# A change to a kernel

A Trainium2 kernel in raw Bass. Each change is traced through the code before it is run; then its result is given, and at the end why.

## The inputs

From the reference program:

~~~python
D_MODEL = 1024
BATCH = 1
SEQ = 512
DEPTH = 1
DEC_BATCH = 8
DEC_SEQ = 4
PAST_LEN = 2048
PAGE_SIZE = 128
H_A = 8
NOPE_DIM = 64
ROPE_DIM = 32
V_DIM = 64
Q_LORA = 768
KV_LORA = 256
MLA_THETA = 10000.0
H_B = 8
HD_B = 64
ROT_B = HD_B // 4
ROPE_THETA = 500000.0
DILATIONS = ((128, 1), (512, 4), (2048, 16))
WIN_MAX = 2048
BAND_BLOCK = 128
Q_BLOCK = 128
D_FF = -(-8 * D_MODEL // (3 * 256)) * 256
PLE_DIM = 256
EPS = 1e-6
NEG_INF = -1e30
B_WIDTH = H_B * HD_B
_A_END = Q_LORA + KV_LORA + ROPE_DIM
SPLIT_POINTS = (Q_LORA, Q_LORA + KV_LORA, _A_END, _A_END + B_WIDTH, _A_END + 2 * B_WIDTH)
IN_WIDTH = _A_END + 3 * B_WIDTH
MIX_WIDTH = H_A * V_DIM + H_B * HD_B
kernel_name = 'hybrid_mla_dilated_swa_decoder_step'
_drawn_inputs = setup_inputs
def setup_inputs(seed: int = 0) -> dict:
    key = jax.random.key(seed)
    keys = list(jax.random.split(key, 40))
    f32 = jnp.float32
    def nrm(shape, scale=1.0):
        return jax.random.normal(keys.pop(), shape, f32) * scale
    def gain(n):
        return 1.0 + 0.05 * jax.random.normal(keys.pop(), (DEPTH, n), f32)
    def dense(i, o):
        return nrm((DEPTH, i, o), i ** -0.5)
    n_pages = PAST_LEN // PAGE_SIZE
    n_used = DEC_BATCH * n_pages
    n_pool = n_used + max(1, n_used // 4)
    win_buf = min(WIN_MAX, PAST_LEN)
    page_table = jax.random.permutation(keys.pop(), n_pool)[:n_used].reshape(DEC_BATCH, n_pages).astype(jnp.int32)
    return {
        'x_prompt': nrm((BATCH, SEQ, D_MODEL)),
        'x_sample': nrm((DEC_BATCH, DEC_SEQ, D_MODEL)),
        'cache_latent': nrm((DEPTH, n_pool, PAGE_SIZE, KV_LORA)),
        'cache_krope': nrm((DEPTH, n_pool, PAGE_SIZE, ROPE_DIM)),
        'cache_swa_k': nrm((DEPTH, DEC_BATCH, win_buf, H_B, HD_B)),
        'cache_swa_v': nrm((DEPTH, DEC_BATCH, win_buf, H_B, HD_B)),
        'page_table': page_table,
        'p_prompt': nrm((DEPTH, BATCH, SEQ, PLE_DIM)),
        'p_sample': nrm((DEPTH, DEC_BATCH, DEC_SEQ, PLE_DIM)),
        'g_attn': gain(D_MODEL),
        'w_in': dense(D_MODEL, IN_WIDTH),
        'g_qa': gain(Q_LORA),
        'w_qb': dense(Q_LORA, H_A * (NOPE_DIM + ROPE_DIM)),
        'g_kva': gain(KV_LORA),
        'w_kvb': dense(KV_LORA, H_A * (NOPE_DIM + V_DIM)),
        'g_qn': gain(NOPE_DIM),
        'g_qr': gain(ROPE_DIM),
        'g_kn': gain(NOPE_DIM),
        'g_kr': gain(ROPE_DIM),
        'g_qs': gain(HD_B),
        'g_ks': gain(HD_B),
        'g_oa': gain(H_A * V_DIM),
        'g_ob': gain(B_WIDTH),
        'w_o': dense(MIX_WIDTH, D_MODEL),
        'g_ffn': gain(D_MODEL),
        'w_gate': dense(D_MODEL, D_FF),
        'w_up': dense(D_MODEL, D_FF),
        'w_down': dense(D_FF, D_MODEL),
        'g_ple': gain(D_MODEL),
        'w_ple_gate': dense(D_MODEL, D_MODEL),
        'b_ple_gate': nrm((DEPTH, D_MODEL), 0.02),
        'w_ple_proj': dense(PLE_DIM, D_MODEL),
    }
def setup_inputs(seed=0):
    import zlib
    import numpy as np
    out = dict(_drawn_inputs(seed))
    spreads = {}
    factors = {'g_qr': 5.034, 'g_kn': 2.971, 'g_ple': 8.0, 'b_ple_gate': 52.78}
    for name, (base, spread) in spreads.items():
        noise = np.random.default_rng([zlib.crc32(name.encode()), seed]).standard_normal(out[name].shape)
        drawn = base * np.exp(spread * noise) if base else spread * noise
        out[name] = __import__('jax').numpy.asarray(drawn.astype(out[name].dtype))
    for name, factor in factors.items():
        out[name] = (out[name] * factor).astype(out[name].dtype)
    return out
~~~

## The kernel

This version passes the check below. Parts that the changes do not touch are left out, as marked.

~~~python
from contextlib import ExitStack
import concourse.bass as bass
from concourse import mybir
F32 = mybir.dt.float32
F32R = mybir.dt.float32r
I32 = mybir.dt.int32
ACT = mybir.ActivationFunctionType
ALU = mybir.AluOpType
AX = mybir.AxisListType
MAX_ALL = bass.bass_isa.ReduceOp.max
P = 128
D = 1024
KD = D // P
NP_ = 512
NB, NQ = 8, 4
NS = NB * NQ
T = NP_ + NS
HT = T // 2
H = 8
NOPE, ROPE, HQ = 64, 32, 96
QL, KVL = 768, 256
KQ, KC = QL // P, KVL // P
# ... lines 23 to 25 left out
HP = H // 2
# ... lines 27 to 30 left out
NEG = -1e30
# ... lines 32 to 35 left out
U_LAT, U_KR, U_QS, U_KS, U_VS, U_SP = 6, 8, 9, 13, 17, 23
# ... lines 37 to 51 left out
C_MA = 5 * P
Z_64, Z_32, Z_CQ, Z_LAT = (C_Z + 32 * i for i in range(4))
C_MB = C_MA + 512
C_CS = C_MB + 512
C_SS = C_CS + T
C_CQ = C_SS + T
# ... lines 58 to 64 stand in the diff
C_X = C_M8 + 8
C_E1 = C_X + 2 * P
C_E2 = C_E1 + 16
NC_ = C_E2 + 16
G_ATT, G_FFN, G_PLE, B_PLE, G_QA, G_KVA, G_QN, G_KN, G_QS, G_KS, G_OA, G_OB, G_EPS, G_QR, G_KR, G_EPS2, G_EPS3, NG = (
    0, 8, 16, 24, 32, 38, 40, 41, 42, 43, 44, 48, 52, 53, 54, 55, 56, 57)
# ... lines 71 to 77 left out
def build(nc, x, cst, gains, win, wqb, wk, wv, wkt, wo, wgu, wdn, wdn2, wpl, plt, pgt, pgl, ck, cv, pt,
          y, o_lat, o_kr, o_ks, o_vs, o_ck, o_cv):
    with ExitStack() as ctx:
# ... lines 81 to 104 left out
        QN, QR = aT[:, 0:HP, :], uT[:, U_SP:U_SP + 2, :]
# ... lines 106 to 113 left out
        kv1 = at("kv1", [P, H * T], o_b)
# ... lines 115 to 117 left out
        KN = kv2[:, 0:2048].rearrange("p (t n) -> p t n", n=512)
# ... lines 119 to 128 left out
        C = sb("C", [P, NC_])
        G = sb("G", [P, NG])
        wK = sb("wK", [P, KC, 512])
        wV = sb("wV", [P, KC, 512])
        sq = sb("sq", [P, 2, T])
        R = sb("R", [P, 2, T])
# ... lines 135 to 151 left out
        xs = sb("xs", [P, T])
# ... lines 153 to 163 left out
        ps = [ctx.enter_context(nc.psum_tensor(f"ps{i}", [P, 2, 512], F32)) for i in range(4)]
# ... lines 165 to 175 left out
        n_rc, n_bc = sem("norm_reciprocal"), sem("norm_spread")
        n_sq, n_squ, n_rt, n_out, n_rot, n_nc, n_rope = (sem(n) for n in (
# ... lines 178 to 204 left out
        def cm(off, rows=slice(0, P), n=P):
            return C[rows, off:off + n]
        FULL, MID = slice(0, P), slice(NOPE, HQ)
        groups = []
        def group(tiles, gain, n=None, z=None, w=T, rope=None, split=None, acc=False, nr=2, wcol=None, late=False):
            groups.append(dict(src=tiles, dst=tiles, rows=FULL, n=n, gain=gain, z=z, w=w, rope=rope, split=split, acc=acc,
                               nr=nr, wcol=wcol, late=late))
            return len(groups) - 1
# ... lines 213 to 216 left out
        g_kr = group([uT[:, U_KR, :]], G_KR, z=Z_32, rope=rope_a, nr=4, wcol=C_X)
        g_lat = group([uT[:, U_LAT + k, :] for k in range(KC)], G_KVA, z=Z_LAT, wcol=C_W + 2 * P)
        g_qs = [group([uT[:, U_QS + i, :]], G_QS, z=Z_64, rope=rope_b, wcol=C_W + i * P) for i in range(HP)]
        g_ks = [group([uT[:, U_KS + i, :]], G_KS, z=Z_64, rope=rope_b, wcol=C_W + (HP + i) * P) for i in range(HP)]
        g_cq = group([None] * KQ, None, z=Z_CQ, nr=0)
        g_qr = [group([QR[:, i, :]], G_QR, z=Z_32, rope=rope_a, nr=4, wcol=C_X + i * P) for i in range(2)]
        g_qn = [group([QN[:, i, :]], G_QN, z=Z_64, wcol=C_W + (HP + i) * P) for i in range(HP)]
        g_oa = group([aT[:, k, :] for k in range(HP)], G_OA, H * HD, split=(oHi, oLo))
        g_ob = group([aT[:, HP + k, :] for k in range(HP)], G_OB, H * HD, split=(oHi[:, HP:KD, :], oLo[:, HP:KD, :]))
        g_f = group([hT[:, k, :] for k in range(KD)], G_FFN, D, split=a_split, acc=True, late=True)
        g_p = group([hT[:, k, :] for k in range(KD)], G_PLE, D, split=a_split, acc=True, late=True)
        g_kn = [group([KN[:, i, :]], G_KN, z=Z_64, w=NP_, wcol=C_W + i * P) for i in range(HP)]
        packs = [[g_x], [g_kr, g_lat], g_qs + g_ks, [g_cq] + g_qr + g_qn, g_kn, [g_oa], [g_ob], [g_f], [g_p]]
        P_X, P_IN, P_S, P_QH, P_KH, P_OA, P_OB, P_F, P_P = range(len(packs))
        pack_of = {g: (p, t) for p, gs in enumerate(packs) for t, g in enumerate(gs)}
        roots = [P_IN, P_KH, P_S, P_QH, P_OA, P_OB, P_F, P_P]
        rt_no = {p: i + 1 for i, p in enumerate(roots)}
        sums_free = {P_IN: 0, P_KH: 0, P_S: rt_no[P_IN], P_QH: rt_no[P_S], P_OA: rt_no[P_QH],
# ... lines 235 to 241 stand in the diff
        rope_no = {g: i + 1 for i, g in enumerate(turning)}
        tiles_before = [sum(len(g["src"]) for g in groups[1:i]) for i in range(len(groups) + 1)]
        sums_before = [sum(1 if g["acc"] else len(g["src"]) for g in groups[1:i]) for i in range(len(groups) + 1)]
        accs_before = [sum(len(g["src"]) for g in groups[:i] if g["acc"]) for i in range(len(groups) + 1)]
        splits_before = [sum(len(g["src"]) for g in groups[:i] if g["split"]) for i in range(len(groups) + 1)]
        def spread_pair(g):
            return ps[3 - g_qn.index(g) % 2] if g in g_qn else ps[2] if g == g_qr[1] else ps[3]
        def rot_pair(g):
            return ps[g_qr.index(g)] if g in g_qr else ps[3]
        def row_of(g):
            p, t = pack_of[g]
            return sum(groups[x]["nr"] for x in packs[p][:t])
# ... lines 254 to 261 stand in the diff
            if k >= 2:
                nc.scalar.wait_ge(n_squ, k - 1)
            nc.scalar.activation(sq[:, k % 2, 0:q["w"]], q["src"][j], ACT.Square).then_inc(n_sq, 1)
        def norm_squares(g):
            for j in range(len(groups[g]["src"])):
                norm_square(g, j)
        def acc_square(g, j, m=0):
# ... lines 269 to 272 left out
            src = hT[:, bass.ds(m + j, 1), :].rearrange("p t n -> p (t n)")
            nc.scalar.activation(sq[:, j % 2, :], src, ACT.Square).then_inc(n_sq, 1)
        def acc_clear(g):
            nc.vector.memset(R[:, 1 - pack_of[g][0] % 2, :], 0.0).then_inc(n_clr, 1)
        def dve_accumulate(g, j, m=0):
            acc = R[:, 1 - pack_of[g][0] % 2, :]
            nc.vector.wait_ge(n_clr, [x for x in range(len(groups)) if groups[x]["acc"]].index(g) + 1)
            nc.vector.wait_ge(n_acc, m + (accs_before[g] + j))
            nc.vector.wait_ge(n_sq, m + (tiles_before[g] + j + 1))
            nc.vector.tensor_tensor(acc, sq[:, j % 2, :], acc, ALU.add).then_inc(n_acc, 1)
        def raw_hi(g, j):
            gc = groups[g]["gain"] + j
            if g == g_x:
                nc.scalar.wait_ge(s_x[j // 2], 16)
            nc.scalar.activation(aHi[:, j, :], hT[:, j, :], ACT.Copy, scale=G[:, gc:gc + 1]).then_inc(n_hi, 1)
        def raw_lo(g, j):
            gc = groups[g]["gain"] + j
            nc.vector.wait_ge(n_hi, splits_before[g] + j + 1)
            nc.vector.scalar_tensor_tensor(out=aLo[:, j, :], in0=hT[:, j, :], scalar=G[:, gc:gc + 1], in1=aHi[:, j, :].bitcast(F32),
                                           op0=ALU.mult, op1=ALU.subtract).then_inc(n_lo, 1)
        def norm_root(p):
            g, w, rows = packs[p][-1], groups[packs[p][-1]]["w"], sum_rows(p)
            if p == P_KH:
                nc.scalar.wait_ge(kn_s, HP)
            else:
                nc.scalar.wait_ge(n_squ, sums_before[g + 1])
            if p in root_free:
# ... lines 300 to 308 stand in the diff
                k = splits_before[g] + j
                nc.scalar.wait_ge(n_tmp, k + 1 - KD)
                nc.scalar.activation(q["split"][0][:, j, :], tmp[:, k % 2, :], ACT.Copy).then_inc(n_hi, 1)
        def sqrt_table():
            nc.scalar.activation(warm[:, :], G[:, G_EPS:G_EPS + 1], ACT.Sqrt)
        def act_norm_split(p, between=None):
            if not groups[packs[p][0]]["acc"]:
                norm_squares(packs[p][0])
# ... lines 317 to 319 left out
            act_hi(packs[p][0])
        def dve_lo(g, j):
            q = groups[g]
# ... lines 323 to 332 left out
            nc.vector.wait_ge(w_hi, i + (u + 1))
            nc.vector.tensor_tensor(wLo[:, u % 2, 0:width], ring[:, u % 2, 0:width], wHi[:, u % 2, 0:width].bitcast(F32),
                                    ALU.subtract).then_inc(w_lo, 1)
        def sum_ones(g):
            q, p = groups[g], pack_of[g][0]
            out = sum_rows(p)
# ... lines 339 to 353 stand in the diff
        def pe_norm(g):
            q, p = groups[g], pack_of[g][0]
            if q["acc"]:
                hw, out = q["w"] // 2, sum_rows(p)
                nc.tensor.wait_ge(n_rt, sums_free[p])
                nc.tensor.wait_ge(n_acc, accs_before[g + 1])
                for a in range(2):
                    last = nc.tensor.matmul(ps[2][out, a, 0:hw], sum_ones(g), R[:, 1 - p % 2, a * hw:(a + 1) * hw],
                                            start=True, stop=True)
                last.then_inc(n_squ, 1)
                return
            for j in range(len(q["src"])):
# ... lines 366 to 376 stand in the diff
            nc.tensor.wait_ge(n_out, out_no[g])
            for a in range(2):
                last = nc.tensor.matmul(rot_pair(g)[:, a, 0:HT], C[:, q["rope"][0]:q["rope"][0] + P],
                                        q["dst"][0][:, a * HT:(a + 1) * HT], start=True, stop=True)
            last.then_inc(n_rot, 1)
        def pool_cos(g):
            q = groups[g]
            nc.gpsimd.wait_ge(n_out, out_no[g])
            if rope_no[g] > 1:
                nc.gpsimd.wait_ge(n_rope, rope_no[g] - 1)
            nc.gpsimd.tensor_tensor(tmp[:, 0, :], q["dst"][0], C[:, q["rope"][1]:q["rope"][1] + T],
                                    ALU.mult).then_inc(n_nc, 1)
        chain = dict(base=0, n=0)
        def link(ins):
            chain["n"] += 1
            ins.then_inc(dve, 1)
# ... lines 393 to 400 stand in the diff
            halves = lambda x: x.rearrange("p (a n) -> p a n", a=2)
            if q["z"] is None:
                nc.vector.wait_ge(n_rc, rt_no[p])
            else:
                nc.vector.wait_ge(n_bc, spread_no[g])
            for j, (src, dst) in enumerate(zip(q["src"], q["dst"])):
                gc = q["gain"] + (j if len(q["src"]) > 1 else 0)
                if q["split"]:
# ... lines 409 to 411 left out
                    nc.vector.scalar_tensor_tensor(out=tmp[:, k % 2, :], in0=src, scalar=G[rows, gc:gc + 1], in1=R[rows, p % 2, 0:w],
# ... lines 413 to 418 left out
                last = nc.vector.scalar_tensor_tensor(out=halves(dst), in0=halves(src), scalar=G[rows, gc:gc + 1], in1=spread_pair(g)[rows, :, 0:w // 2],
                                                      op0=ALU.mult, op1=ALU.mult)
            if q["split"]:
                dve_lo(g, len(q["src"]) - 1)
# ... lines 423 to 426 left out
        def dve_rope(g):
            q, i = groups[g], rope_no[g]
# ... lines 429 to 431 left out
            nc.vector.tensor_tensor(tmp[:, 1, :].rearrange("p (a n) -> p a n", a=2), rot_pair(g)[:, :, 0:HT],
                                    C[:, q["rope"][2]:q["rope"][2] + T].rearrange("p (a n) -> p a n", a=2),
# ... lines 434 to 437 left out
        def dve_norm_split(p, between=None):
            dve_recip(p)
            dve_scale(packs[p][0], between)
        def mm3(u, cols, pair, rows, x, i=0, k0=0, nk=KD, kw=P, step=0, parts=None, mid=None):
            if i is not None:
                nc.tensor.wait_ge(w_lo, i + (u + 1))
            hi, lo = wHi[:, u % 2, :], wLo[:, u % 2, :]
            for k in range(nk):
                if step:
                    nc.tensor.wait_ge(parts or n_lo, step + k)
                c = slice((k0 + k) * kw, (k0 + k) * kw + cols)
                for z, (w, xx) in enumerate(((hi, x[0]), (hi, x[1]), (lo, x[0]))):
                    for a in range(2):
                        ins = nc.tensor.matmul(pair[rows, a, 0:HT], w[:, c], xx[:, k, a * HT:(a + 1) * HT],
# ... lines 452 to 455 left out
        def sp_weight(u, src, i=0):
            if u >= 2:
                nc.sync.wait_ge(w_lo, i + (u - 1))
            nc.sync.dma_start(ring[:, u % 2, 0:src.shape[-1]], src).then_inc(w_in_[u % 2], 16)
        def sp_weight_loop(u0, n, src):
            pairs = src.rearrange("(f j) p n -> j f p n", j=2)
# ... lines 462 to 466 left out
        def own(h):
            return slice((h % 2) * HD, (h % 2) * HD + HD)
# ... lines 469 to 481 left out
        def _(sp):
            sp.dma_start(G[:, :], gains).then_inc(s_g, 16)
# ... lines 484 to 488 left out
            sp.dma_start(C[:, 0:C_MA], cst[:, 0:C_MA]).then_inc(s_c, 16)
            sp.dma_start(C[:, C_MA:], cst[:, C_MA:]).then_inc(s_c2, 16)
# ... lines 491 to 521 left out
            sp.wait_ge(a_pv, 2 * H)
# ... lines 523 to 526 left out
            sp.wait_ge(a_pv, 4 * H)
            load_win_k(0)
            sp.wait_ge(a_o, H)
# ... lines 530 to 559 left out
        def _(pool):
# ... lines 561 to 572 left out
            pool.tensor_tensor(xs[:, :], hT[:, 0, :], hT[:, 0, :], ALU.mult).then_inc(x_acc, 1)
            for k in range(1, KD):
# ... lines 575 to 580 left out
                pool.tensor_tensor(xs[:, :], xs[:, :], tmp[:, k % 2, :], ALU.add).then_inc(x_acc, 1)
# ... lines 582 to 589 left out
            pool.wait_ge(n_rope, rope_no[g_ks[-1]])
# ... lines 591 to 607 left out
        def _(act):
# ... lines 609 to 614 left out
            def key_copy(n):
# ... lines 616 to 620 left out
                act.activation(QR[:, n % 2, 0:NP_], KN[:, n, :], ACT.Square).then_inc(kn_q, 1)
            def vs_copy(t):
# ... lines 623 to 625 left out
                act.activation(vB[:, t, :] if t < 4 else vNew[0:NS, :], ps[3][0:n, t % 2, :], ACT.Copy,
                               scale=rT[0:n, t:t + 1]).then_inc(vs_ev, 1)
            def x_root():
                act.wait_ge(x_mm, 1)
                act.activation(rT[:, 0:4], ps[3][:, 0, 496:500], ACT.Sqrt, scale=1.0 / D, bias=G[:, G_EPS:G_EPS + 1])
                act.activation(rT[0:NS, 4:5], ps[3][0:NS, 0, 500:501], ACT.Sqrt, scale=1.0 / D,
                               bias=G[0:NS, G_EPS:G_EPS + 1]).then_inc(x_rt, 1)
# ... lines 633 to 656 left out
            for d in range(D_CQ, NIN):
# ... lines 658 to 661 left out
                act.activation(sq[:, k % 2, :].rearrange("p (a n) -> p a n", a=2), ps[d % 2][:, :, 0:HT], ACT.Square).then_inc(n_sq, 1)
                act.activation(cqHi[:, j, :].rearrange("p (a n) -> p a n", a=2), ps[d % 2][:, :, 0:HT], ACT.Copy,
                               scale=G[:, G_QA + j:G_QA + j + 1]).then_inc(cq_hi, 1)
# ... lines 665 to 667 left out
            for h in range(NQT):
                act.wait_ge(w_used, W_QB + h + 1)
                act.activation((QR[:, h, :] if h < 2 else QN[:, h - 2, :]).rearrange("p (a n) -> p a n", a=2),
                               ps[(NIN + h) % 2][:, :, 0:HT], ACT.Copy).then_inc(qb_ev, 1)
# ... lines 672 to 683 left out
            act.wait_ge(n_rope, rope_no[g_ks[-1]])
# ... lines 685 to 688 left out
            act.activation(rkN[:, :], rkN[:, :], ACT.Sqrt, scale=1.0 / NOPE, bias=G[0:NS, G_EPS:G_EPS + 1]).then_inc(k_rt, 1)
# ... lines 690 to 721 left out
            def key_root(b):
                act.wait_ge(k_ss, (b + 1) * NPG)
                act.activation(ssq[:, b % 2, :], ssq[:, b % 2, :], ACT.Sqrt, scale=1.0 / NOPE,
                               bias=G[:, G_EPS:G_EPS + 1]).then_inc(k_rt, 1)
# ... lines 726 to 728 left out
            def win_exps(b):
                act.activation(E[:, S_WIN:], S[:, S_WIN:], ACT.Exp, bias=nm[:, 1:2], accum_out=den[:, 1:2]).then_inc(m_e, 1)
            def scaled(b):
# ... lines 732 to 735 left out
                act.activation(On[:, KVL:], ps[3][:, 1, :], ACT.Copy, scale=rec[:, 1:2]).then_inc(m_on, 1)
# ... lines 737 to 751 left out
            act.activation(aT[:, 0:HP, NP_:T], ps[0][:, 0, 0:HP * NS].rearrange("p (c n) -> p c n", c=HP), ACT.Copy).then_inc(oa_ev, 1)
# ... lines 753 to 756 left out
            norm_root(P_OA)
# ... lines 758 to 760 left out
            norm_root(P_OB)
# ... lines 762 to 771 left out
            def act_ffn(w0, wd, tiles, width, before, after):
                def gate_up(f, j, nxt):
# ... lines 774 to 779 left out
                    act.activation(dst, sq[:, j, :], ACT.Copy).then_inc(h_hi, 1)
# ... lines 781 to 816 left out
            def act_ple(m, j, more):
                act.wait_ge(pl_rs, m + (j + 1))
                act.activation(tmp[:, j, :], tmp[:, j, :], ACT.Sigmoid, bias=G[:, bass.ds(m + (B_PLE + j), 1)]).then_inc(pl_act, 1)
                if more:
                    act_weight(W_PL + j + 2, PL_WIDE, m)
            with act.Fori(0, KD - 2, 2) as m:
                for j in range(2):
                    act_ple(m, j, True)
            for j in range(2):
                act_ple(KD - 2, j, False)
        @block.tensor
# ... lines 828 to 839 stand in the diff
                for t in range(5):
                    n = P if t < 4 else NS
                    last = mm(ps[3][0:n, 0, 496 + t:497 + t], xs[:, t * P:t * P + n], C[:, C_ONE:C_ONE + 1], start=True, stop=True)
                last.then_inc(x_mm, 1)
            def in_tile(d):
                if d >= 2:
# ... lines 846 to 848 left out
                mm3(W_IN + d, P, ps[d % 2], FULL, a_split, step=1 if d == 0 else 0, mid=pe_mid.get(d)).then_inc(w_used, 1)
            def query(h):
# ... lines 851 to 855 left out
                mm3(W_QB + h, P, ps[d % 2], FULL, (cqHi, cqLo), nk=KQ, step=0 if h else 1, parts=cq_lo,
# ... lines 857 to 867 left out
            def keys(n):
                if n < 2:
                    pe.wait_ge(vs_ev, n + 4)
                    pe.wait_ge(n_out, out_no[g_lat])
                    pe.wait_ge(s_wk, 32)
                else:
                    pe.wait_ge(k_ev, n - 1)
                for k in range(KC):
                    last = mm(ps[3][:, (n + 1) % 2, :], wK[:, k, n * P:(n + 1) * P], uT[:, U_LAT + k, 0:NP_],
                              start=(k == 0), stop=(k == KC - 1))
# ... lines 878 to 887 stand in the diff
                pe.wait_ge(k_ev, HP)
                pe.wait_ge(n_out, out_no[g_kn[n]] - 1)
                pe_spread(g_kn[n])
            heads_b = g_qs + g_ks
            def b_spread(i):
                if i == 0:
                    pe.wait_ge(n_out, out_no[g_kn[-1]])
                elif i == 1:
                    pe.wait_ge(n_out, out_no[heads_b[0]])
# ... lines 897 to 899 left out
            def b_rot(i):
                if i + 1 < len(heads_b):
                    pe.wait_ge(n_out, out_no[heads_b[i + 1]])
# ... lines 903 to 909 left out
            def lat_spread():
                pe.wait_ge(n_out, out_no[g_kr])
                pe_spread(g_lat)
            def kr_rot():
                pe.wait_ge(n_out, out_no[g_lat])
# ... lines 915 to 922 left out
            pe_post = {1: each((pe.wait_ge, s_c, 16), (pe_sum, g_kr)), 2: each((pe_sum, g_lat, 0)), 3: each((x_sum, P_IN), (pe_sum, g_lat, 1)), 4: x_mean, 5: kr_spread, 6: lat_spread,
# ... lines 924 to 927 left out
                       12: each((pe_sum, g_ks[0]), (key_sum, 2), (key_sum, 3)),
                       13: each((pe_sum, g_ks[1]), (key_spread, 0)), 14: each((pe_sum, g_ks[2]), (key_spread, 2)),
                       15: each((x_sum, P_S), (pe_sum, g_ks[3]))}
            pe_post.update({16: each((pe_sum, g_cq, 0))})
            pe_post.update({17 + i: each((pe_sum, g_cq, 1 + i), (b_spread, 1 + i)) for i in range(5)})
            pe_post.update({22: each((pe_sum, g_qr[0]), (b_spread, 6)), 23: each((pe_sum, g_qr[1]), (b_spread, 7)),
                            24: each((pe_sum, g_qn[0])), 25: each((pe_sum, g_qn[1]))})
# ... lines 935 to 938 left out
            def values_of(t):
                n = P if t < 4 else NS
                out = ps[1][:, t, :] if t < 2 else ps[0][:, t - 2, :] if t < 4 else ps[3][0:NS, 0, :]
                for k in range(KC):
                    last = mm(out, uT[:, U_LAT + k, t * P:t * P + n], (wV if t < 4 else wK)[:, k, :],
                              start=(k == 0), stop=(k == KC - 1))
                last.then_inc(v_mm, 1)
            pe_sum(g_qn[2])
# ... lines 947 to 949 left out
            x_sum(P_QH)
            pe_sum(g_qn[3])
# ... lines 952 to 954 left out
            pe.wait_ge(n_rr, rope_no[g_ks[-1]])
            values_of(4)
            for k in range(KC):
                last = pe.transpose(ps[3][0:NS, 1, k * P:(k + 1) * P], uT[:, U_LAT + k, NP_:T], cm(C_ID))
# ... lines 959 to 968 left out
            pe.wait_ge(n_out, out_no[g_qn[0]])
            pe_spread(g_qn[2])
            pe.wait_ge(n_out, out_no[g_qn[1]])
            pe_spread(g_qn[3])
            pe.wait_ge(n_rope, len(turning))
            pe.wait_ge(n_out, out_no[g_qn[3]])
# ... lines 975 to 1092 left out
            def row_max(b):
# ... lines 1094 to 1097 left out
                mm(ps[2][:, 1, 0:8], cm(C_DH), mX[:, :, :].rearrange("p a n -> p (a n)"), start=True, stop=True).then_inc(m_mx, 1)
            def values(b):
# ... lines 1100 to 1114 left out
                mm(ps[2][:, 1, 8:10], cm(C_DH), den[:, :], start=True, stop=True).then_inc(m_dn, 1)
            def turned(b):
                pe.wait_ge(m_on, b + 1)
                for c in range(HP):
                    mm(ps[2][:, 1, 64 + c * 8:72 + c * 8], On[:, KVL + c * P:KVL + (c + 1) * P],
                       C[:, C_DH + c * 8:C_DH + (c + 1) * 8], start=True, stop=True)
                for c in range(KC):
                    last = mm(ps[2][:, 1, 128 + c * 32:160 + c * 32], On[:, c * P:(c + 1) * P], C[:, C_DH:C_DH + 32],
# ... lines 1123 to 1125 left out
            pe.wait_ge(a_o, H)
# ... lines 1127 to 1138 left out
            for h in range(H):
                r = slice((h % 2) * HD, (h % 2) * HD + HD)
                for c in range(KC):
                    last = mm(ps[0][r, 0, (h // 2) * NS:(h // 2 + 1) * NS], wV[:, c, h * HD:(h + 1) * HD], oAbs[:, c, h, :],
# ... lines 1143 to 1146 left out
            for m in range(KD):
                if m >= 2:
                    pe.wait_ge(wo_ev, m - 1)
                mm3(W_O + m, P, ps[m % 2], FULL, o_split, step=0 if m else splits_before[g_oa] + 1).then_inc(w_used, 1)
            def pe_ffn(w0, wd, tiles, before):
                def gate_up(f, j, step=0):
                    pe.wait_ge(gu_ev[j], f + before // 2)
                    for z in range(2):
                        if before and j == 0:
                            pe.wait_ge(dn_ev[z], KD // 2)
                        mm3(w0 + 2 * j + z, P, ps[2 * j + z], FULL, a_split, i=f * 4, step=0 if z else step).then_inc(w_used, 1)
                        if step and not z:
                            pe_norm(g_f)
                if not before:
                    gate_up(0, 0, splits_before[g_f] + 1)
                    pe.wait_ge(n_rt, rt_no[P_F])
# ... lines 1163 to 1166 left out
                def down(m, j, **ready):
                    mm3(wd + j, P, ps[j], FULL, (hidHi, hidLo), i=m * 2, nk=tiles, **ready).then_inc(w_used, 1)
# ... lines 1169 to 1177 left out
            def ple(m, j, step=0):
                pe.wait_ge(pl_ev[j], m)
                mm3(W_PL + j, P, ps[2 * j], FULL, a_split, i=m * 2, step=step)
# ... lines 1181 to 1183 left out
                mm3(W_PL + j, P, ps[2 * j + 1], FULL, (plHi, plLo), i=None, k0=KD, nk=2).then_inc(w_used, 1)
            ple(0, 0, splits_before[g_p] + 1)
            pe.wait_ge(n_rt, rt_no[P_P])
            ple(0, 1)
            with pe.Fori(1, KD // 2) as m:
                for j in range(2):
                    ple(m, j)
        @block.vector
# ... lines 1192 to 1197 stand in the diff
                raw_lo(g_x, j)
                if j == 1:
                    dve_weight(0, W_WIDE)
            dve_weight(1, W_WIDE)
            def x_recip():
                v.wait_ge(x_rt, 1)
                v.reciprocal(rT[:, 0:4], rT[:, 0:4])
                v.reciprocal(rT[0:NS, 4:5], rT[0:NS, 4:5]).then_inc(x_rc, 1)
            def key_scale(n):
                dve_scale(g_kn[n])
            def cq_rest(j):
                v.wait_ge(cq_hi, j + 1)
                v.scalar_tensor_tensor(out=cqLo[:, j, :].rearrange("p (a n) -> p a n", a=2), in0=ps[(D_CQ + j) % 2][:, :, 0:HT],
                                       scalar=G[:, G_QA + j:G_QA + j + 1],
                                       in1=cqHi[:, j, :].rearrange("p (a n) -> p a n", a=2).bitcast(F32),
                                       op0=ALU.mult, op1=ALU.subtract).then_inc(cq_lo, 1)
            heads_b = g_qs + g_ks
# ... lines 1215 to 1217 left out
            dve_post = {3: lambda: dve_recip(P_IN), 4: x_recip, 5: lambda: dve_scale(g_kr), 6: lambda: dve_scale(g_lat),
                        12: lambda: dve_recip(P_KH), 13: lambda: key_scale(0), 14: lambda: key_scale(2), 15: lambda: dve_recip(P_S)}
# ... lines 1220 to 1231 left out
            dve_recip(P_QH)
# ... lines 1233 to 1235 left out
            v.tensor_reduce(rkN[:, :], tmp[0:NS, 1, 0:512].rearrange("p (h d) -> p h d", h=H), AX.X, ALU.add).then_inc(kn_ss, 1)
            v.wait_ge(k_rt, 1)
            link(v.reciprocal(rkN[:, :], rkN[:, :]))
            dve_rope(g_qr[0])
            dve_scale(g_qn[0])
            dve_rope(g_qr[1])
            for g in g_qn[1:]:
                dve_scale(g)
            for n in range(len(units) + LAG_PV + 1):
# ... lines 1245 to 1250 left out
                if n == NEW:
                    v.wait_ge(p_new, 1)
                    pair = score_pair(N_PLACE)
                    bhq = lambda x: x.rearrange("p (b h q) -> p b h q", b=NB, h=H)
                    link(v.tensor_tensor(bhq(tN[:, 0, :]), bhq(pair[0:NS, 1, 0:256]),
                                         rkN[:, :].unsqueeze(1).unsqueeze(3).broadcast_to([NS, NB, H, NQ]), ALU.mult))
                    link(v.tensor_tensor(tN[:, 0, :], pair[0:NS, 1, 256:512], tN[:, 0, :], ALU.add))
                    v.scalar_tensor_tensor(out=tN[:, 0, :], in0=tN[:, 0, :], scalar=SC_A, in1=C[0:NS, C_MN:C_MN + NB * 32],
                                           op0=ALU.mult, op1=ALU.add)
                    link(v.scalar_tensor_tensor(out=tN[:, 1, :], in0=pair[0:NS, 0, 0:256], scalar=SC_B,
                                                in1=C[0:NS, C_MX:C_MX + NB * 32], op0=ALU.mult, op1=ALU.add))
                    v.sem_inc(p_nr, 1)
                    link(v.transpose(sNew[:, :, :].rearrange("p a n -> p (a n)"), tN[:, :, :].rearrange("p a n -> p (a n)")))
                    v.tensor_reduce(mNew[0:NS, :, :], sNew[:, :, :].rearrange("p a (b n) -> p a b n", n=32), AX.X,
                                    ALU.max).then_inc(p_nw, 1)
                if n < len(units):
# ... lines 1267 to 1271 left out
                    for z in range(2):
                        v.wait_ge(a_s, 2 * n + z + 1)
                        v.tensor_tensor_reduce(probs_of(n, z)[:, 0:w], score_pair(place(n))[:, z, 0:w], C[:, mask:mask + w],
# ... lines 1275 to 1287 left out
                if n >= LAG_PV + 1:
                    p, i = units[n - LAG_PV - 1]
                    if i == 3:
                        v.wait_ge(a_pv, n - LAG_PV)
                        v.tensor_copy(aT[:, p, 0:NP_], ps[2][:, (n - LAG_PV - 1) // 4 % 2, :]).then_inc(a_o, 1)
# ... lines 1293 to 1301 left out
                if n == 10:
                    v.wait_ge(n_rope, len(turning))
                    v.tensor_scalar(qg[:, :, :], QN[:, :, NP_:T], G[:, G_KN:G_KN + 1], None, ALU.mult).then_inc(p_read, 1)
# ... lines 1305 to 1358 left out
            def recip(b):
                v.wait_ge(m_dn, b + 1)
                v.reciprocal(rec[:, :], ps[2][:, 1, 8:10]).then_inc(m_rc, 1)
# ... lines 1362 to 1402 left out
            def dve_ffn(w0, wd, tiles, width, before, after):
                def gate_up(f, j, nxt):
                    dve_weight(w0 + 2 * j + 2, nxt, f * 4)
                    rs = R[:, P_F % 2, :].rearrange("p (a n) -> p a n", a=2)
                    v.wait_ge(n_rc, rt_no[P_F])
# ... lines 1408 to 1411 left out
                    v.tensor_tensor(sq[:, j, :].rearrange("p (a n) -> p a n", a=2), ps[2 * j + 1][:, :, 0:HT], rs,
# ... lines 1413 to 1415 left out
                    v.tensor_tensor(sq[:, j, :], sq[:, j, :], tmp[:, j, :], ALU.mult).then_inc(h_tmp, 1)
# ... lines 1417 to 1419 left out
                    v.tensor_tensor(hidLo[:, one, :].rearrange("p a n -> p (a n)"), sq[:, j, :],
# ... lines 1421 to 1428 left out
                def down(m, j, u, wide, i, split=True):
                    v.wait_ge(w_used, m + (wd + j + 1))
                    h2 = hT[:, bass.ds(m + j, 1), :].rearrange("p t (a n) -> p (t a) n", a=2)
                    v.tensor_tensor(h2, ps[j][:, :, 0:HT], h2, ALU.add).then_inc(dn_ev[j], 1)
# ... lines 1433 to 1460 left out
            def ple(m, j, more):
                v.wait_ge(n_rc, rt_no[P_P])
                v.wait_ge(w_used, m + (W_PL + j + 1))
                v.tensor_tensor(tmp[:, j, :].rearrange("p (a n) -> p a n", a=2), ps[2 * j][:, :, 0:HT],
                                R[:, P_P % 2, :].rearrange("p (a n) -> p a n", a=2), ALU.mult).then_inc(pl_rs, 1)
                v.wait_ge(pl_act, m + (j + 1))
                t2 = tmp[:, j, :].rearrange("p (a n) -> p a n", a=2)
                o2 = sq[:, j, :].rearrange("p (a n) -> p a n", a=2)
                v.tensor_tensor(o2, ps[2 * j + 1][:, :, 0:HT], t2, ALU.mult).then_inc(pl_mul, 1)
# ... lines 1470 to 1479 left out
def constants():
    import numpy as np
    c = np.zeros((P, NC_), np.float32)
    i = np.arange(P)
    c[:, C_ONE:C_ONE + P] = 1
    c[:64, Z_64 + 15] = c[64:, Z_64 + 16] = 1 / HD
    for j in range(4):
        c[32 * j:32 * j + 32, Z_32 + 15 + j] = 1 / ROPE
    c[:, Z_CQ:Z_CQ + 32] = EPS / QL
# ... lines 1489 to 1497 stand in the diff
        inv = np.float32(theta) ** (-np.arange(half, dtype=np.float32) / np.float32(half))
        ang = pos[None] * inv[:, None]
        c[:, cs:cs + T] = 1
        for s0 in starts:
            for j in range(half):
# ... lines 1503 to 1509 left out
    def multiplicity(dist):
        n = sum((dist >= 0) & (dist <= w) & (dist % d == 0) for w, d in ((128, 1), (512, 4), (2048, 16)))
# ... lines 1512 to 1516 left out
    q = np.arange(NQ)
    older = 16 * np.arange(STR)[:, None] + np.arange(4)[None]
    key = np.concatenate([older.ravel(), np.arange(PAST - REC, PAST)]).reshape(NTW, 4, 32)
    for s in range(4):
        dist = PAST + q[:, None] - key[:, s].reshape(1, -1)
        c[32 * s:32 * s + 32, C_MW:C_MW + NTW * 32] = np.tile(multiplicity(dist), (H, 1))
    c[:, C_DH:C_DH + P] = i[:, None] % 32 == i[None] % 32
    c[:, C_M8:C_M8 + 8] = -1.0 * (i[:, None] // 32 == np.arange(8)[None] % 4)
    for b in range(NB):
        same = (np.arange(NS)[:, None] // NQ == b)
        dist = q[None] - np.arange(NS)[:, None] % NQ
        c[:NS, C_MN + b * 32:C_MN + (b + 1) * 32] = np.tile(np.where(same & (dist >= 0), 0, NEG), (1, H))
        c[:NS, C_MX + b * 32:C_MX + (b + 1) * 32] = np.tile(np.where(same, multiplicity(dist) * SC_B, NEG), (1, H))
    return c
def kernel(**inputs):
# ... lines 1532 to 1540 left out
    w_in, w_kvb = a["w_in"][0], a["w_kvb"][0].reshape(KVL, H, 2, NOPE)
    a_end = QL + KVL + ROPE
    in_cols = [np.tile(np.arange(a_end - ROPE, a_end), 4)]
    in_cols += [QL + P * m + np.arange(P) for m in range(2)] + [a_end + 1024 + P * m + np.arange(P) for m in range(HP)]
    in_cols += [a_end + P * m + np.arange(P) for m in range(2 * HP)] + [P * m + np.arange(P) for m in range(KQ)]
    head = HQ * np.arange(H)[:, None]
    q_rope, q_nope = head + NOPE + np.arange(ROPE)[None], head + np.arange(NOPE)[None]
# ... lines 1548 to 1555 left out
    for name, col in (("g_qn", G_QN), ("g_kn", G_KN), ("g_qr", G_QR), ("g_kr", G_KR)):
        gains[:, col] = np.tile(a[name][0], P // a[name].shape[-1])
    for name, col in (("g_qs", G_QS), ("g_ks", G_KS)):
# ... lines 1559 to 1562 left out
    old = np.arange(PAST - REC).reshape(STR, 16).T
    order = np.concatenate([old[4:].ravel(), old[:4].T.ravel(), np.arange(PAST - REC, PAST)])
    tok = lambda p, s: np.concatenate([p.reshape(NP_, -1), s.reshape(NS, -1)])
    arr = dict(
# ... lines 1567 to 1573 left out
        wkt=w_kvb[:, :, 0].reshape(KVL, HP, 2, NOPE).transpose(2, 3, 1, 0).reshape(P, HP, KVL),
# ... lines 1575 to 1597 left out
    def rows(x, width):
# ... lines 1599 to 1611 left out
~~~

## The check

Each version is built for the chip and then run in the instruction-level simulator with its race detector on. The run must end, and the outputs must be finite and agree with the reference within bounds. A version can fail by a data race, a semaphore race, a deadlock, NaN or inf, wrong values, a read of memory that it has not written, or a refusal by the build. The simulator fills memory that was never written with NaN and refuses most reads of bytes that still belong to an earlier tile. The race detector takes semaphore waits and drains, with what follows from them, as order. Queue order serves between TensorE's matmuls and transposes, except in the row-tile case below; on another engine it does not order a compute instruction's write after an earlier compute instruction's read, whatever the distance. It also counts as data races, when nothing orders them, two engines on one PSUM bank and 32-partition quadrant, reads included; two matmuls from different row tiles of one tiling mode into one bank and quadrant; and two Pool instructions in which different Q7 cores both read or both write the same 16 partitions, the cores being counted from each operand's start partition. A wait on an engine's compute instruction covers its earlier compute instructions. Most reads of SBUF or PSUM bytes last written under another tensor's name are refused, padding included.

## Change 1, to the kernel above

~~~diff
--- before.py
+++ after.py
@@ -58,7 +58,7 @@
 C_SQ = C_CQ + T
 C_MN = C_SQ + T
 C_MX = C_MN + NB * 32
-C_W, W_ROW = C_MN, 32
+C_W = C_MN
 C_MW = C_MN + H * P
 C_DH = C_MW + NTW * 32
 C_M8 = C_DH + P
@@ -235,7 +235,7 @@
                      P_OB: rt_no[P_OA], P_F: rt_no[P_OB], P_P: rt_no[P_F]}
         scaled = [g_kr, g_lat] + g_kn + g_qs + g_ks + g_qr + g_qn + [g_oa, g_ob, g_f, g_p]
         out_no = {g: i + 1 for i, g in enumerate(scaled)}
-        root_free = {P_QH: out_no[g_lat], P_OA: out_no[g_qn[-1]], P_OB: out_no[g_ks[-1]],
+        root_free = {P_KH: out_no[g_lat], P_QH: out_no[g_kn[-1]], P_OA: out_no[g_qn[-1]], P_OB: out_no[g_ks[-1]],
                      P_F: out_no[g_oa], P_P: out_no[g_ob]}
         spread_no = {g: i + 1 for i, g in enumerate(g for g in scaled if groups[g]["z"] is not None)}
         turning = [g_kr] + g_qs + g_ks + g_qr
@@ -254,8 +254,12 @@
         def sum_rows(p):
             if groups[packs[p][0]]["z"] is None:
                 return FULL
-            base = NOPE if p == P_KH else W_ROW
-            return slice(base, base + sum(groups[g]["nr"] for g in packs[p]))
+            return slice(64, 96 + sum(groups[g]["nr"] for g in packs[p]))
+        def root_slot(p):
+            return 1 if p == P_KH else p % 2
+        def half_rows(p, a):
+            rows = sum_rows(p)
+            return slice(rows.start + 32, rows.stop) if a else slice(rows.start, rows.stop - 32)
         def norm_square(g, j=0):
             q = groups[g]
             k = sums_before[g] + j
@@ -300,9 +304,16 @@
                 nc.scalar.wait_ge(n_out, root_free[p])
             scale = 1.0 / groups[g]["n"] if groups[g]["n"] else 1.0
             eps = {P_IN: G_EPS2, P_S: G_EPS2, P_QH: G_EPS3}.get(p, G_EPS)
-            nc.scalar.activation(R[rows, p % 2, 0:w].rearrange("p (a n) -> p a n", a=2),
-                                 ps[2][rows, :, 0:w // 2], ACT.Sqrt, scale=scale,
-                                 bias=G[rows, eps:eps + 1]).then_inc(n_rt, 1)
+            if groups[g]["z"] is None:
+                nc.scalar.activation(R[rows, p % 2, 0:w].rearrange("p (a n) -> p a n", a=2),
+                                     ps[2][rows, :, 0:w // 2], ACT.Sqrt, scale=scale,
+                                     bias=G[rows, eps:eps + 1]).then_inc(n_rt, 1)
+                return
+            for a in range(2):
+                rows = half_rows(p, a)
+                last = nc.scalar.activation(R[rows, root_slot(p), 0:w // 2], ps[2][rows, 1 if p == P_KH else 0, 0:w // 2], ACT.Sqrt, scale=scale,
+                                            bias=G[rows, eps:eps + 1])
+            last.then_inc(n_rt, 1)
         def act_hi(g):
             q = groups[g]
             for j in range(len(q["src"])):
@@ -339,15 +350,16 @@
             if q["z"] is None:
                 return C[:, C_ONE:C_ONE + P]
             start = q["z"] + (15 - row_of(g) if q["nr"] else 0)
-            return C[:, start:start + out.stop - out.start]
+            return C[:, start:start + out.stop - out.start - 32]
         def pe_sum(g, j=0):
             q, (p, t) = groups[g], pack_of[g]
-            hw, out, k = q["w"] // 2, sum_rows(p), tiles_before[g] + j
+            hw, k = q["w"] // 2, tiles_before[g] + j
             if t == 0 and j == 0 and sums_free[p]:
                 nc.tensor.wait_ge(n_rt, sums_free[p])
             nc.tensor.wait_ge(n_sq, k + 1)
             for a in range(2):
-                last = nc.tensor.matmul(ps[2][out, a, 0:hw], sum_ones(g), sq[:, k % 2, a * hw:(a + 1) * hw],
+                out = FULL if q["z"] is None else half_rows(p, a)
+                last = nc.tensor.matmul(ps[2][out, a if q["z"] is None else 0, 0:hw], sum_ones(g), sq[:, k % 2, a * hw:(a + 1) * hw],
                                         start=(j == 0 and t == 0), stop=(j == len(q["src"]) - 1 and g == packs[p][-1]),
                                         skip_group_check=True)
             last.then_inc(n_squ, 1)
@@ -366,11 +378,12 @@
                 pe_sum(g, j)
         def pe_spread(g):
             q, p = groups[g], pack_of[g][0]
-            hw, src = q["w"] // 2, sum_rows(p)
+            hw = q["w"] // 2
             nc.tensor.wait_ge(n_rc, rt_no[p])
             for a in range(2):
+                src = half_rows(p, a)
                 last = nc.tensor.matmul(spread_pair(g)[:, a, 0:hw], C[src, q["wcol"]:q["wcol"] + P],
-                                        R[src, p % 2, a * hw:(a + 1) * hw], start=True, stop=True)
+                                        R[src, root_slot(p), 0:hw], start=True, stop=True)
             last.then_inc(n_bc, 1)
         def pe_rot(g):
             q = groups[g]
@@ -393,8 +406,9 @@
             nc.vector.wait_ge(dve, chain["base"] + chain["n"])
         def dve_recip(p):
             rows, w = sum_rows(p), groups[packs[p][-1]]["w"]
+            w = w if groups[packs[p][-1]]["z"] is None else w // 2
             nc.vector.wait_ge(n_rt, rt_no[p])
-            nc.vector.reciprocal(R[rows, p % 2, 0:w], R[rows, p % 2, 0:w]).then_inc(n_rc, 1)
+            nc.vector.reciprocal(R[rows, root_slot(p), 0:w], R[rows, root_slot(p), 0:w]).then_inc(n_rc, 1)
         def dve_scale(g, between=None):
             q, p = groups[g], pack_of[g][0]
             rows, w = q["rows"], q["w"]
@@ -828,12 +842,12 @@
         def _(pe):
             mm = nc.tensor.matmul
             def x_sum(p):
-                out = sum_rows(p)
                 start = C_E2 if p == P_QH else C_E1
                 pe.wait_ge(s_c2, 16)
                 pe.wait_ge(x_acc, KD)
                 for a in range(2):
-                    mm(ps[2][out, a, 0:HT], C[:, start:start + out.stop - out.start], xs[:, a * HT:(a + 1) * HT],
+                    out = half_rows(p, a)
+                    mm(ps[2][out, 0, 0:HT], C[:, start:start + out.stop - out.start], xs[:, a * HT:(a + 1) * HT],
                        start=False, stop=False, skip_group_check=True)
             def x_mean():
                 pe.wait_ge(x_acc, KD)
@@ -878,10 +892,10 @@
                 last.then_inc(k_mm, 1)
             def key_sum(n):
                 g = g_kn[n]
-                out, hw = sum_rows(P_KH), NP_ // 2
+                hw = NP_ // 2
                 pe.wait_ge(kn_q, n + 1)
                 for a in range(2):
-                    last = mm(ps[2][out, a, 0:hw], sum_ones(g), QR[:, n % 2, a * hw:(a + 1) * hw], start=(n == 0),
+                    last = mm(ps[2][half_rows(P_KH, a), 1, 0:hw], sum_ones(g), QR[:, n % 2, a * hw:(a + 1) * hw], start=(n == 0),
                               stop=(n == HP - 1), skip_group_check=True)
                 last.then_inc(kn_s, 1)
             def key_spread(n):
@@ -1192,6 +1206,7 @@
         def _(v):
             for used in (h_tmp, pl_mul):
                 v.sem_inc(used, FIRST)
+            link(v.memset(R[:, :, :], 1.0))
             v.wait_ge(s_g, 16)
             for j in range(KD):
                 v.wait_ge(s_x[j // 2], 16)
@@ -1489,9 +1504,9 @@
     c[:, C_E1:C_E1 + 16] = EPS / D
     c[:, C_E2:C_E2 + 16] = EPS * EPS / D
     c[:, Z_LAT + 15:Z_LAT + 17] = 1 / KVL
-    c[W_ROW:W_ROW + 16, C_W:C_W + H * P] = np.arange(16)[:, None] == np.arange(H * P)[None] // 64
-    c[NOPE:NOPE + 8, C_W:C_W + HP * P] = np.arange(8)[:, None] == np.arange(HP * P)[None] // 64
-    c[W_ROW:W_ROW + 8, C_X:C_X + 2 * P] = np.arange(8)[:, None] == np.arange(2 * P)[None] // 32
+    for r in (64, 96):
+        c[r:r + 16, C_W:C_W + H * P] = np.arange(16)[:, None] == np.arange(H * P)[None] // 64
+        c[r:r + 8, C_X:C_X + 2 * P] = np.arange(8)[:, None] == np.arange(2 * P)[None] // 32
     c[:, C_ID:C_ID + P] = np.eye(P)
     pos = np.concatenate([np.arange(NP_), np.tile(PAST + np.arange(NQ), NB)]).astype(np.float32)
     def rope(rot, cs, sn, starts, half, theta):
~~~

### Trace

1. The hunks, in order.
- Constants: `W_ROW` goes, `C_W = C_MN` stays.
- `root_free`: gains `P_KH: out_no[g_lat]`; `P_QH` moves from `out_no[g_lat]` to `out_no[g_kn[-1]]` (semaphore `n_out`).
- `sum_rows` becomes rows 64 to 96+n; `root_slot` and `half_rows` are new (R slot, and rows 64.. or 96.. per half).
- `norm_root`: two activations for packs with `z`, from bank 0 of `ps[2]` (bank 1 for P_KH) into R columns 0:w//2.
- `sum_ones`, `pe_sum`: width n, output rows by half, one bank.
- `pe_spread`: the K rows are those of the half, the slot is `root_slot`, the columns 0:hw.
- `dve_recip`: w halves for `z` packs, with the new slot.
- `x_sum`, `key_sum`: the new rows and banks.
- Vector block: `link(v.memset(R[:, :, :], 1.0))`, on semaphore `dve`.
- `constants()`: patterns of C_W and C_X at rows 64 and 96.

2. Shapes. The sums of `nr` are: P_IN 4+2 = 6, P_S 8*2 = 16, P_QH 0+4+4+8 = 16, P_KH 8. `sum_rows` gives 64:102, 64:112, 64:112, 64:104. `half_rows(p, 0)` gives 64:70, 64:80, 64:80, 64:72, and half 1 gives 96:102, 96:112, 96:112, 96:104. `out.stop - out.start - 32` in `sum_ones` gives 6, 16, 16, 8, which matches M in each case. The start `z + 15 - row_of` runs from z+15 down to z+1, and z+15+16 = z+31 stays within the 32 columns. `x_sum` takes `out` from `half_rows`, so its width is 6 or 16, within the 16 columns of C_E1 and C_E2. Widths agree.

3. Legality. Sums use K = 128 with outputs starting at partitions 64 and 96, each in one quadrant. Spreads use operands starting at 64 or 96 with K at most 16 and outputs starting at 0. The Trainium skill's page on TensorE puts tile positions at 0/32/64/96, so both are legal. ACT and Vector accesses start at 64 or 96; the widest is 48 partitions from 64. Columns are 272 or 256, under 512.

4. Do the two halves, now sharing a bank, clear each other's accumulation? With j == 0 and t == 0, `start` is true for a = 0 (quadrant 2) and then for a = 1 (quadrant 3). The Trainium skill's PSUM page makes the zero region bank × written quadrants, so the second start leaves quadrant 2 alone. Later groups of the pack have start false and add on bits already set. `x_sum(P_IN)` comes at post 3, after `pe_sum(g_kr)` at post 1 started both quadrants; `x_sum(P_S)` comes after `pe_sum(g_ks[2])`; `x_sum(P_QH)` after `pe_sum(g_qn[2])`. The accumulation holds.

5. P_KH sums now share quadrants with P_S sums, interleaved at posts 12 to 15. `key_sum` writes bank 1 (`ps[2][half_rows(P_KH, a), 1, 0:hw]`) and `pe_sum` writes bank 0 for packs with `z`. The starts of `key_sum(0)` clear bank 1 only. The P_KH root reads bank 1 while PE may write `g_ks` sums in bank 0: different banks, no collision.

6. Bank 0 reuse. P_S sums wait for `n_rt` >= rt_no[P_IN] = 1, P_QH sums for rt_no[P_S] = 3. `n_rt` is incremented by the second activation only, and a wait on it covers the first. For bank 1, `sums_free[P_KH]` is 0: who used it before? Printed lines place `x_mean` and keys in `ps[3]`; `ps[2]` otherwise receives the spreads of g_qr[1], g_qn[1], g_qn[3], all after `n_rc` >= rt_no[P_QH], hence after the P_KH root. No earlier printed user exists.

7. R slots. P_IN uses slot 1, P_KH 1, P_S 0, P_QH 1. Before, P_KH sat in slot 0 on other rows; now it overwrites P_IN's rows 64:72 and 96:104. Can the P_KH root write while PE still reads P_IN's R for the `g_lat` spread? The root waits for `n_out` >= out_no[g_lat] = 2; that scale follows `wait_ge(n_bc, spread_no[g_lat])`, incremented by the last spread matmul. Likewise P_QH waits for out_no[g_kn[-1]] = 2+4 = 6, after every P_KH spread. P_OA (slot 1) waits for g_qn[-1] and P_OB (slot 0) for g_ks[-1]. All overwrites are guarded.

8. Can the new waits deadlock? `n_out` = 2 is already needed by `keys(n)`, before any key sum. `n_out` = 6 is required by `b_spread(1)` at post 17 (`heads_b[0]` asks even more), before `pe_sum(g_qn[3])`, which the P_QH root needs anyway. Neither adds a cycle.

9. Gap rows. `dve_recip` reads 64:96+n including rows 64+n to 95, which no root writes. The first is P_IN, rows 70:96 of slot 1, columns 0:272. The memset wrote 1.0 there, and `link` waits on `dve` before Vector goes on. For P_KH the gap is 72:96, for P_QH 80:96; P_KH used only 64:72, so the gaps still hold 1, whose reciprocal is 1. Slot 0 for P_S: gap 80:96, also 1. No NaN and no unwritten read.

10. Memset against ACT's first write of R: is it ordered? The P_IN root waits for `n_squ`, from PE, whose queue earlier waited in `mm3` for `w_lo` and `n_lo`, incremented by Vector after the linked memset. The chain memset → w_lo → PE → n_squ → ACT closes it. The extra `dve` increment is counted by `chain["n"]`, so later links shift by one together. Some uses of `link` in loops are left out.

11. Spread constants. For r in (64, 96), row r+k of C_W is 1 where column//64 == k, k = 0..15. `g_lat` at C_W+256 picks k = 4, 5, and `row_of(g_lat)` is 4. g_qn[i] at C_W+(4+i)*128 picks 8+2i, and `row_of` is 8+2i. g_kn[i] picks 2i. C_X picks k = 0..7, with zeros at rows r+8..r+15 for the K = 16 spread. The mask writes at C_MN and C_MX touch rows 0:32 only, and C_MW starts at C_MN+1024, past C_W's 1024 columns. The spread multiplies by finite R rows. Correct values follow.

12. Row tiles in the spread: a = 0 runs from row tile 64 into bank 0 of the pair, a = 1 from row tile 96 into bank 1. They may overlap, but in different banks. Every later spread keeps the same tile per bank, so two row tiles of these spreads never meet in one bank. The increment on the a = 1 matmul covers a = 0, since matmuls complete in program order. Overwriting of a spread's result stays behind the `n_out` waits.

13. Bias rows: `G[rows, eps:eps + 1]` now reads rows 64.. and 96.. of G_EPS2 and G_EPS3. The lines that fill them are left out; G_EPS is read over all rows elsewhere. A remaining `W_ROW` in an unseen line cannot be judged either.

14. Weighing: no printed line shows a fault. The riskiest new access is P_KH's root overwriting slot 1 rows used by P_IN, closed by `root_free`'s `P_KH: out_no[g_lat]`; next is the gap read in `dve_recip`, closed by the linked memset. The forecast is that the version will pass, with the unseen epsilon columns as residual doubt.

Verdict before the run: it passes the check (chance of passing: 86 in 100).

### Result

The version passed the check. It also gave the right result on a Trainium2 chip.

## Why change 1 passed

A near version produced NaN or inf:

~~~text
NonfiniteError: dt.float32@kv2_63_set:[[4096, 128], [1, 512]]_acted has 34816 nonfinite elements, 53.125%
~~~

From that version to this one (the hunks that bear on the fault; 5 others are left out):

~~~diff
--- before.py
+++ after.py
@@ -255,6 +255,7 @@
             if groups[packs[p][0]]["z"] is None:
                 return FULL
-            base = NOPE if p == P_KH else 0
-            return slice(base, base + 32 + sum(groups[g]["nr"] for g in packs[p]))
+            return slice(64, 96 + sum(groups[g]["nr"] for g in packs[p]))
+        def root_slot(p):
+            return 1 if p == P_KH else p % 2
         def half_rows(p, a):
             rows = sum_rows(p)
@@ -1504,7 +1505,6 @@
     c[:, C_E2:C_E2 + 16] = EPS * EPS / D
     c[:, Z_LAT + 15:Z_LAT + 17] = 1 / KVL
-    for r in (0, 32):
+    for r in (64, 96):
         c[r:r + 16, C_W:C_W + H * P] = np.arange(16)[:, None] == np.arange(H * P)[None] // 64
-        c[NOPE + r:NOPE + r + 8, C_W:C_W + HP * P] = np.arange(8)[:, None] == np.arange(HP * P)[None] // 64
         c[r:r + 8, C_X:C_X + 2 * P] = np.arange(8)[:, None] == np.arange(2 * P)[None] // 32
     c[:, C_ID:C_ID + P] = np.eye(P)
~~~

The change moves the spread's constant rows to 64 and 96. In `constants()` the two masks are written later with `c[:NS, C_MN + b * 32:...]` and `c[:NS, C_MX + b * 32:...]`. They cover rows 0:32 of 512 columns, and `C_W = C_MN`. The spread pattern must therefore stay out of those rows. `for r in (64, 96)` together with `return slice(64, 96 + ...)` does that; the kernel before the change had `W_ROW = 32`.

The near version used `base = NOPE if p == P_KH else 0` and `for r in (0, 32)`. For `g_lat` in P_IN, half 0 took its spread weights from rows 0:6, where the mask had replaced the ones by `NEG` or other mask values; `g_kr` reads `C_X`, which the masks leave alone. `g_lat` reads columns from `C_W + 2 * P`, which is `C_MX`, where different-batch entries are -1e30. Half 1, from row 32, was intact.

The message fits: 34816 = 128 × 272, out of 128 × 512, is 53.125%, and 272 is `HT`, one half. It names a 512-column block of `kv2`, of which `KN` is a view. Likely latents of about 1e30 made keys whose `ACT.Square` overflows; the message does not name the instruction. The deciding rule comes from the code: a later write to the same constant cells wins.

The trace in hindsight. Step 11 decided it: masks in rows 0:32 only, pattern at 64 and 96.

Step 5, "interleaved at posts 12 to 15": the printed `key_sum` calls in `pe_post` are both at post 12; 13 and 14 hold `key_spread`, 15 neither.

Step 6, "`ps[2]` otherwise receives the spreads": it also receives the accumulated norm sums, row maxima and attention output, all later.

Step 7, "P_IN's rows 64:72 and 96:104": those are P_KH's rows; P_IN's roots fill 64:70 and 96:102. The guard is unaffected.

Step 9, "P_KH used only 64:72": it also used 96:104, outside the gap.

Steps 10 and 13 rested partly on left-out lines. The pass settles any leftover `W_ROW` and shows that the epsilon rows broke nothing in the check; the correct chip run agrees on values.

To carry over. When rows of a packed constant table are moved, list every later write to the same columns with its row range, and check that each matmul operand slice stays outside those rows.
